# A change to a kernel

A Trainium2 kernel in Tile. Each change is traced through the code before it is run; then its result is given, and at the end why.

## The inputs

From the reference program:

~~~python
D_MODEL = 1024
BATCH = 1
SEQ = 512
DEPTH = 1
RET_HEADS = 8
RET_DK = 64
RET_DV = 128
DN_HEADS = 8
DN_DK = 128
DN_DV = 128
CHUNK = 128
SHORT_CONV = 4
FFN_CONV = 3
D_FF = 2816
ROPE_BASE = 10000.0
EPS = 1e-6
GN_EPS = 1e-5
RET_QK = RET_HEADS * RET_DK
RET_V = RET_HEADS * RET_DV
DN_QK = DN_HEADS * DN_DK
DN_V = DN_HEADS * DN_DV
SPLITS = (RET_QK, RET_QK, RET_V, RET_V, DN_QK, DN_QK, DN_V, DN_V, DN_HEADS, DN_HEADS, D_MODEL, D_MODEL)
D_IN = sum(SPLITS)
DN_CONV_CH = 2 * DN_QK + DN_V
kernel_name = "retention_gated_deltanet_convffn_hybrid"
_drawn_inputs = setup_inputs
def setup_inputs(seed: int = 0) -> dict:
    key = jax.random.key(seed)
    ks = jax.random.split(key, 20)
    f32 = jnp.float32
    nrm = lambda k, shape, s: jax.random.normal(k, shape, f32) * s
    dt = jnp.exp(jax.random.uniform(ks[6], (DEPTH, DN_HEADS), f32, np.log(1e-3), np.log(1e-1)))
    return {
        "x": jax.random.normal(ks[0], (BATCH, SEQ, D_MODEL), f32),
        "g_mix": 1.0 + nrm(ks[1], (DEPTH, D_MODEL), 0.05),
        "w_in": nrm(ks[2], (DEPTH, D_MODEL, D_IN), D_MODEL ** -0.5),
        "ret_norm_g": 1.0 + nrm(ks[3], (DEPTH, RET_V), 0.05),
        "dn_conv_w": nrm(ks[4], (DEPTH, SHORT_CONV, DN_CONV_CH), SHORT_CONV ** -0.5),
        "dn_a_log": jnp.log(jax.random.uniform(ks[5], (DEPTH, DN_HEADS), f32, 1.0, 16.0)),
        "dn_dt_bias": dt + jnp.log(-jnp.expm1(-dt)),
        "dn_norm_g": 1.0 + nrm(ks[7], (DEPTH, DN_DV), 0.05),
        "w_ret_br": nrm(ks[8], (DEPTH, RET_V, D_MODEL), RET_V ** -0.5),
        "w_dn_br": nrm(ks[9], (DEPTH, DN_V, D_MODEL), DN_V ** -0.5),
        "w_o": nrm(ks[10], (DEPTH, D_MODEL, D_MODEL), D_MODEL ** -0.5),
        "g_ffn": 1.0 + nrm(ks[11], (DEPTH, D_MODEL), 0.05),
        "w_up": nrm(ks[12], (DEPTH, D_MODEL, 2 * D_FF), D_MODEL ** -0.5),
        "ffn_conv_w": nrm(ks[13], (DEPTH, FFN_CONV, 2 * D_FF), FFN_CONV ** -0.5),
        "ffn_conv_b": nrm(ks[14], (DEPTH, 2 * D_FF), 0.01),
        "w_down": nrm(ks[15], (DEPTH, D_FF, D_MODEL), D_FF ** -0.5),
        "g_final": 1.0 + nrm(ks[16], (D_MODEL,), 0.05),
    }
def setup_inputs(seed=0):
    import zlib
    import numpy as np
    out = dict(_drawn_inputs(seed))
    spreads = {}
    factors = {'ret_norm_g': 3.634, 'dn_norm_g': 3.374, 'ffn_conv_b': 8.0}
    for name, (base, spread) in spreads.items():
        noise = np.random.default_rng([zlib.crc32(name.encode()), seed]).standard_normal(out[name].shape)
        drawn = base * np.exp(spread * noise) if base else spread * noise
        out[name] = __import__('jax').numpy.asarray(drawn.astype(out[name].dtype))
    for name, factor in factors.items():
        out[name] = (out[name] * factor).astype(out[name].dtype)
    return out
~~~

## The kernel

This version passes the check below. Parts that the changes do not touch are left out, as marked.

~~~python
import heapq
import math
from contextlib import ExitStack
import numpy as np
import concourse.bacc as bacc
import concourse.bass as bass
import concourse.tile as tile
from concourse import bass_utils, mybir
F32 = mybir.dt.float32
F32R = mybir.dt.float32r
AF = mybir.ActivationFunctionType
ALU = mybir.AluOpType
# ... lines 13 to 15 left out
P = 128
T = 512
D = 1024
NT = T // P
KT = D // P
H = 8
# ... lines 22 to 29 left out
P_GM, P_BA, P_CW, P_RG, P_DG, P_FW, P_FB, P_GF, P_N = 0, 8, 136, 232, 240, 241, 373, 417, 425
C_ID, C_U, C_QD, C_VD, C_GC, C_RC, C_RS, C_N = 0, 128, 256, 768, 776, 780, 1036, 1292
NK = NF // 2
HK = KT // 2
OUT, DOWN = 4, 5
INNER = (HK, HK, HK, HK, HK, NK)
OUT_ORDER = (0, 5, 2, 3, 4, 1, 6)
PRODUCTS = (("w11", "B11"), ("w12", "B21"), ("s2", "T2"), ("s1", "T1"), ("s3", "T3"), ("s4", "B22"), ("w22", "T4"))
WD = {"w11": 0, "w12": 1, "w21": 2, "w22": 3}
SUMS = (("s1", "w21", "w22"), ("s3", "w11", "w21"), ("s2", "w11", "s1"), ("s4", "w12", "s2"))
# ... lines 40 to 61 left out
class Order:
    HOP = 0.3
    def __init__(self):
# ... lines 65 to 70 left out
        self.done = None
    def issue(self, engine, us, banks=()):
        at = self.clock if self.now is None else self.now
        at = max(at, self.free.get(engine, 0.0))
        for b in banks:
            at = max([at, *(t + self.HOP for e, t in self.banks.get(b, {}).items() if e != engine)])
        self.done = self.free[engine] = at + us
        for b in banks:
            self.banks.setdefault(b, {})[engine] = self.done
    def product(self, us):
        self.clock += us
        self.done = self.clock
    def spawn(self, gen, after=0.0):
        self.n += 1
        heapq.heappush(self.tasks, ((self.clock if self.now is None else self.now) + after, self.n, gen))
    def poll(self):
        while self.tasks and self.tasks[0][0] <= self.clock:
            at, _, gen = heapq.heappop(self.tasks)
            self.now, self.done = at, None
            try:
                more = next(gen) or 0.0
                at = (at if self.done is None else self.done + self.HOP) + more
# ... lines 93 to 97 left out
    def hold(self, cond):
        while not cond():
            self.clock = max(self.clock, self.tasks[0][0])
            self.poll()
TABLES = (AF.Exp, AF.Silu, AF.Sigmoid)
# ... lines 103 to 129 left out
            if self.name == "vec" and any(a.tensor.name == self.last for a in aps):
# ... lines 131 to 163 left out
def body(nc, tc, ctx, io):
    sp = nc.sync
    order = Order()
    spawn, poll, hold = order.spawn, order.poll, order.hold
    vec = Engine(order, "vec", nc.vector, vec_cost)
# ... lines 169 to 171 left out
    const = ctx.enter_context(tc.tile_pool(name="const", bufs=1))
    heap = ctx.enter_context(tc.tile_pool(name="heap", bufs=1))
    wp = ctx.enter_context(tc.tile_pool(name="wp", bufs=1))
# ... lines 175 to 178 left out
    small = mix.enter_context(tc.tile_pool(name="small", bufs=1))
    late = []
    HEAP, HEAP2, RAWB, WB = 63, 16, 4, 4
    def S(name, dt=F32):
        return heap.tile([P, T], dt, name=name, tag="s", bufs=HEAP)
    def S2(name, dt=F32):
        return late[0].tile([P, T], dt, name=name, tag="s2", bufs=HEAP2)
    def s4(name, n=4, bufs=16):
        return mini.tile([P, n], F32, name=name, tag=f"n{n}", bufs=bufs)
    def PS(name):
        return psp.tile([P, T], F32, name=name, tag="ps")
    def v3(ap, n=4):
        return ap.rearrange("p (n f) -> p n f", n=n)
    def bc(ap, f=P):
        return ap.unsqueeze(2).to_broadcast([ap.shape[0], ap.shape[1], f])
    def ck(n, f=P):
        return slice(n * f, (n + 1) * f)
    PW = 0.6
    raws, ready = {}, {}
    count = dict(fetch=0, split=0, take=0, plain=0)
    free = [1]
    def fetch():
        while count["fetch"] < len(BLOCKS) and free[0]:
            free[0] -= 1
            i = count["fetch"]
            count["fetch"] += 1
            b = BLOCKS[i]
            n = 512 * b[4] if b[0] == "q" else D
            raw = wp.tile([P, n], F32, name="wraw", tag="wraw", bufs=RAWB)
            if b[0] == "q":
                sp.dma_start(raw, quarter(b[1], b[2])[:, 1024 * b[3]:1024 * b[3] + n])
            else:
                sp.dma_start(raw, io["w"][count["plain"]])
                count["plain"] += 1
            raws[i] = raw
    sums = {(s, n): dram.tile([P, 512 * INNER[s] + 64], F32, name=f"{n}_{s}") for s in range(DOWN + 1) for n, _, _ in SUMS}
    def quarter(s, name):
# ... lines 216 to 218 left out
        return (io["wd"] if s == DOWN else io["wm"][s])[WD[name]]
    made = set()
    def presum(ss, parts):
        todo, late = [], []
        for s in ss:
            steps = [(s, name, i, q) for add in (1, 2) for name, *src in SUMS for i in range(parts) for q in (src[add - 1],)]
# ... lines 225 to 227 left out
        for s, name, i, q, add in todo + late:
# ... lines 229 to 234 left out
    def pace():
        tick = const.tile([P, 1], F32, name="tick", tag="tick", bufs=2)
        tock = const.tile([P, 1], F32, name="tock", tag="tock", bufs=2)
        act.copy(tick, ones[:, :1])
        pool.tensor_scalar(tock, tick, 1.0, None, ALU.mult)
    def presums(todo, *times):
        for start, end, n in times:
            for i in range(n):
                while order.clock < start + (end - start) * i / n:
# ... lines 244 to 248 left out
    def weights():
        i = count["split"]
        if i == len(BLOCKS):
            return
        count["split"] += 1
        while i not in raws:
            yield 0.3
        raw = raws.pop(i)
        n = raw.shape[1]
        hi = wp.tile([P, n], F32R, name="whi", tag="whi", bufs=WB)
        act.copy(hi, raw)
        yield
        if BLOCKS[i][1] == "w_up":
            end = order.clock + 6.0
            while order.free.get("vec", 0.0) > order.now + 0.8 and order.now < end:
                yield 0.3
        lo = wp.tile([P, n], F32R, name="wlo", tag="wlo", bufs=WB)
        vec.tensor_tensor(lo, raw, hi.bitcast(F32), ALU.subtract)
        yield
        ready[i] = (hi, lo)
        free[0] += 1
        fetch()
    def take(kind):
        i = count["take"]
        count["take"] += 1
        assert BLOCKS[i][0] == kind
        hold(lambda: i in ready)
        hi, lo = ready.pop(i)
        n = 8 if kind == "c" else hi.shape[1] // 512
        return v3(hi, n), v3(lo, n)
    def used():
        spawn(weights(), 0.1)
    def mm3(ps, whi, wlo, xhi, xlo, start, stop):
# ... lines 282 to 292 stand in the diff
        return ps
    def dense_c_halves(x, names, ready_half, order_=(0, 1)):
        ws, pss = [], [PS(n) for n in names]
        for hf in order_:
            c = ck(hf, 256)
            for i, ps in enumerate(pss):
                if hf == order_[0]:
                    ws.append(take("c"))
                for k in range(KT):
                    hold(lambda: ready_half(hf, k))
                    mm3(ps[:, c], ws[i][0][:, k], ws[i][1][:, k], x[0][k][:, c], x[1][k][:, c], k == 0, k == KT - 1)
                    poll()
# ... lines 305 to 307 left out
    def dense_r(pss, x, k0=0, nb=4, last=KT, done=None, groups=(range(NT),), tail=1):
        blocks = {}
        parts = [ps if isinstance(ps, list) else [(slice(0, T), ps)] for ps in pss]
        def block(i, ts, part=None):
            if i not in blocks:
                blocks[i] = take("r")
            whi, wlo = blocks[i]
            hold(lambda: all(x(k0 + 2 * i + kk, t) for t in ts for kk in range(2)))
            for t in ts:
                for kk in range(2):
                    k = k0 + 2 * i + kk
                    for c, ps in parts[t] if part is None else (part,):
                        mm3(ps, *x(k, t), whi[:, kk, c], wlo[:, kk, c], k == 0, k == last - 1)
                        poll()
        for ts in groups:
            for i in range(nb - tail):
                block(i, ts)
                if ts is groups[-1]:
                    used()
            for t in ts:
                for n, part in enumerate(parts[t]):
                    for i in range(nb - tail, nb):
                        block(i, (t,), part)
                        if ts is groups[-1] and t == ts[-1] and n == len(parts[t]) - 1:
                            used()
                    spawn(done(t, *part))
    def product(p, opnd, nk, accs, tail=0):
# ... lines 335 to 337 left out
        def block(i, t, c, ps, first):
# ... lines 339 to 341 left out
            for kk in range(whi.shape[1]):
                k = 2 * i + kk
                hold(lambda: opnd(name, k, t))
# ... lines 345 to 350 left out
        for i in range(nb - tail):
            for t in range(2):
                for c, ps, first, _ in accs[t]:
                    block(i, t, c, ps, first)
            used()
        for t in range(2):
            for n, (c, ps, first, then) in enumerate(accs[t]):
# ... lines 358 to 361 left out
                spawn(then, 0.1 if tail else 0.1 + 0.7 * t)
    def by_half(x):
        def get(name, k, t):
            return (name, k) in x and tuple(a[:, ck(t)] for a in x[name, k])
# ... lines 366 to 368 left out
    def combine(raw, k, nk, y, z):
        b11, b12 = halves(raw[k])
        b21, b22 = halves(raw[k + nk])
        (t3, t1), (t2, t4) = halves(y), halves(z)
        vec.tensor_tensor(t3, b22, b12, ALU.subtract)
        vec.scalar_tensor_tensor(t2, t3, -1.0, b11, ALU.mult, ALU.subtract)
        vec.tensor_tensor(t1, b11, b12, ALU.subtract)
        vec.scalar_tensor_tensor(t4, t2, -1.0, b21, ALU.mult, ALU.subtract)
    full = slice(0, T)
    cst = const.tile([P, 256], F32, name="cst")
    cst2 = small.tile([P, C_N - 256], F32, name="cst2")
    prm = const.tile([P, P_N], F32, name="prm")
    ident = cst[:, C_ID:C_ID + P]
    umask = cst[:, C_U:C_U + P]
    ones = const.tile([P, P], F32, name="ones")
    vec.memset(ones, 1.0)
    mhalf = const.tile([P, 4], F32, name="mhalf")
    vec.memset(mhalf, -0.5)
    def rsqrt(out, ms):
        pool.tensor_tensor(out, ms, mhalf[:, :out.shape[1]], ALU.pow)
    def load_rows(src, n, S=S):
        g = [S(f"{n}{i}") for i in range(2)]
        for i in range(2):
            sp.dma_start(g[i], src[ck(i, T)].partition_broadcast(P))
        return g
    def row_scale(ssq, out):
        r = s4("rs", 1)
# ... lines 396 to 398 left out
    def split(dst_hi, dst_lo, src, scale=None):
        if scale is None:
            act.copy(dst_hi, src)
            yield
            vec.tensor_tensor(dst_lo, src, dst_hi.bitcast(F32), ALU.subtract)
        else:
            act.activation(dst_hi, src, AF.Identity, scale=scale)
            yield
            vec.scalar_tensor_tensor(dst_lo, src, scale, dst_hi.bitcast(F32), ALU.mult, ALU.subtract)
        yield
    def transpose4(src, name):
        pt = PS(name)
        for n in range(NT):
            pe.transpose(pt[:, ck(n)], src[:, ck(n)], ident)
        return pt
    xv = io["x"].rearrange("(t p) d -> t p d", p=P)
# ... lines 415 to 468 stand in the diff
        yield
        diag = S("diag")
        vec.tensor_tensor(v3(diag), ident.unsqueeze(1).to_broadcast([P, NT, P]), bc(rr), ALU.mult)
        yield
        pss = PS("pss")
        pe.matmul(pss, ones, diag, start=True, stop=True)
        yield
        R = S("R")
# ... lines 477 to 492 stand in the diff
        free[0] += RAWB - 3
        fetch()
# ... lines 495 to 501 stand in the diff
    def first_split(i, n):
        c = ck(n, T)
        yield from split(first_w[i][0][:, c], first_w[i][1][:, c], first_raw[i][:, c])
        first_ready.add((i, n))
# ... lines 506 to 517 stand in the diff
        return const.tile([P, H, NT], F32, name=name)
    def flat(a):
        return a.rearrange("p h n -> p (h n)")
    beta, G, nG, eG, egl, ekd = (hn(n) for n in ("beta", "G", "nG", "eG", "egl", "ekd"))
    g_dram = dram.tile([32, P], F32, name="g_dram")
    e_dram = dram.tile([32, P], F32, name="e_dram")
    have = set()
    def decays(pba):
        while not scale:
            yield 0.3
        ba_c = S("ba_c")
        vec.tensor_tensor(ba_c[:32], pba[:32], scale[0][:32], ALU.mult)
        two = const.tile([32, 16], F32, name="two")
        vec.tensor_tensor(two, ident[:32, :16], ident[:32, 16:32], ALU.add)
        yield
        pbt = PS("pbt")
        for t in range(NT):
            pe.matmul(pbt[:, ck(t, 16)], ba_c[:32, ck(t)], two, start=True, stop=True)
        ba = const.tile([P, NT, 16], F32, name="ba")
        e = const.tile([P, NT, 16], F32, name="e")
        ea = const.tile([P, H], F32, name="ea")
        yield
        vec.tensor_copy(ba, pbt[:, :64].rearrange("p (t c) -> p t c", c=16))
        vec.tensor_tensor(ba[:, :, 8:], ba[:, :, 8:], dtb.unsqueeze(1).to_broadcast([P, NT, H]), ALU.add)
        vec.scalar_tensor_tensor(e, ba, -1.0, ba, ALU.mult, ALU.min)
        yield
        act.activation(e, e, AF.Exp)
        act.activation(ea, alog, AF.Exp)
# ... lines 546 to 557 left out
        vec.scalar_tensor_tensor(pl, ba[:, :, 8:], 0.0, pl, ALU.max, ALU.add)
        gneg = hn("gneg")
        vec.scalar_tensor_tensor(gneg.rearrange("p h n -> p n h"), pl, -1.0,
                                 ea.unsqueeze(1).to_broadcast([P, NT, H]), ALU.mult, ALU.mult)
        num, den = t48("num"), t48("den")
        vec.scalar_tensor_tensor(num, ba[:, :, :8], 0.0, e[:, :, :8], ALU.is_ge, ALU.max)
# ... lines 564 to 567 left out
        pg = PS("pg")
        pe.matmul(pg[:, :32], umask, flat(gneg), start=True, stop=True)
        pe.matmul(pg[:, 32:64], ones, flat(gneg), start=True, stop=True)
# ... lines 571 to 575 left out
        vec.tensor_tensor(ekd, gl, G, ALU.subtract)
# ... lines 577 to 581 left out
        pgt = PS("pgt")
# ... lines 583 to 585 left out
        gt = const.tile([32, 2 * P], F32, name="gt")
        vec.tensor_copy(gt, pgt[:32, :2 * P])
        sp.dma_start(g_dram, gt[:, :P])
        sp.dma_start(e_dram, gt[:, P:])
        have.add("G")
    em, egb = {}, {}
    def row_of(d, h):
        return d[4 * h:4 * h + 4, :].rearrange("n f -> (n f)").partition_broadcast(P)
    def decay_tiles(hs):
        while "G" not in have:
            yield 0.3
        for h in hs:
            while h >= GH and "o" not in heads[h - GH]["got"]:
# ... lines 599 to 601 left out
    def decay_tile(h):
        gb = S(f"gb{h}")
        sp.dma_start(gb, row_of(g_dram, h))
# ... lines 605 to 607 left out
        act.activation(gb, gb, AF.Exp, scale=-1.0)
        yield
        em[h] = gb
    def conv_silu(ps, ci, name):
        w = prm[:, P_CW + 4 * ci:P_CW + 4 * ci + 4]
        acc = S(name)
        act.activation(acc, ps, AF.Identity, scale=w[:, 3:4])
        yield
        for j in (2, 1, 0):
            s = 3 - j
            vec.scalar_tensor_tensor(acc[:, s:], ps[:, :T - s], w[:, j:j + 1], acc[:, s:], ALU.mult, ALU.add)
        yield
        act.activation(acc, acc, AF.Silu)
# ... lines 621 to 638 left out
    heads = [dict(h=h, got=set()) for h in range(H)]
    keys = [0]
    def k_front(hd, ps):
        h = hd["h"]
        kT = hd["kT"] = yield from conv_silu(ps, 8 + h, f"k{h}")
        while h >= GH and "o" not in heads[h - GH]["got"]:
# ... lines 645 to 648 left out
        pkk = PS("pkk")
# ... lines 650 to 654 left out
        ssk = s4("ssk")
        for n in range(NT):
            act.activation(A[:, ck(n)], pkt[:, ck(n)], AF.Square, accum_out=ssk[:, n:n + 1])
        while "G" not in have:
            yield 0.3
        for n in range(NT):
            act.activation(ktok[:, ck(n)], pkt[:, ck(n)], AF.Identity, scale=ekd[:, h, n:n + 1])
        yield -0.9
        vec.tensor_scalar(ssk, ssk, EPS, None, ALU.add)
        rk = s4("rk")
# ... lines 665 to 667 left out
        while h not in em:
# ... lines 669 to 677 left out
        pool.affine_select(v3(em[h]), v3(em[h]), [[0, NT], [1, P]], ALU.is_ge, 0.0, base=0, channel_multiplier=-1)
        hd["c1"], hd["c2"] = c1, c2
        yield
        for b in range(4):
            sp.dma_start(a_dram[h // GH][b, h % GH].rearrange("n i j -> i n j"), v3(A)[R32[b], :, R32[b]])
        hd["got"].add("k")
    def row_decay(h):
        gb = S(f"egb{h}")
        sp.dma_start(gb, row_of(e_dram, h))
        return gb
    def q_front(hd, ps):
        h = hd["h"]
        gb = row_decay(h) if "G" in have else None
        qT = hd["qT"] = yield from conv_silu(ps, h, f"q{h}")
# ... lines 692 to 694 left out
        ssq = s4("ssqq")
# ... lines 696 to 700 left out
        rq = s4("rq")
# ... lines 702 to 706 left out
        while "k" not in hd["got"]:
# ... lines 708 to 710 left out
        pqk = PS("pqk")
# ... lines 712 to 719 left out
    def v_front(hd, ps):
        vT = yield from conv_silu(ps, 16 + hd["h"], f"v{hd['h']}")
        while "k" not in hd["got"]:
# ... lines 723 to 727 left out
        for n in range(NT):
            act.activation(hd["vtok"][:, ck(n)], pvt[:, ck(n)], AF.Identity, scale=hd["c1"][:, n:n + 1])
        hd["got"].add("v")
    def solve(g):
        group = heads[g * GH:(g + 1) * GH]
        while not all("k" in hd["got"] for hd in group):
            yield 0.3
        while g > 0 and not all("o" in hd["got"] for hd in heads[(g - 1) * GH:g * GH]):
# ... lines 736 to 738 left out
        for i in range(2):
            sp.dma_start(sa[i][:NP], adv[:, :, ck(i, 16)])
# ... lines 741 to 745 left out
        for j in range(31):
            shp = [NP, j + 1, 31 - j]
            a = sa[j // 16][:NP, j + 1:, j % 16].unsqueeze(1).to_broadcast(shp)
            tv, xv_ = v3(tmp[:NP, :(j + 1) * (31 - j)], j + 1), xx[:NP, :j + 1, j + 1:]
            vec.tensor_tensor(tv, a, xx[:NP, :j + 1, j:j + 1].to_broadcast(shp), ALU.mult)
            vec.tensor_tensor(xv_, xv_, tv, ALU.subtract)
            yield
        sp.dma_start(x_dram[g].rearrange("b h n i j -> (b h n) (i j)"), xx[:NP].rearrange("p a b -> p (a b)"))
        for b in range(4):
            sp.dma_start(tt_all[R32[b], :, R32[b]], x_dram[g][b].rearrange("h n j i -> j (h n) i"))
        yield 13.5
        spawn(solve_up(group))
    def solve_up(group):
        tt, ta, R = tt_all, ta_all, R32
        A = [v3(hd["A"])[:, n] for hd in group for n in range(NT)]
        for b, c in ((0, 0), (1, 1), (2, 0)):
            vec.transpose(ta[R[b], :, ck(c, 32)], tt[R[b], :, R[b]])
        pm = PS("pm0")
# ... lines 764 to 772 left out
        pm = PS("pm1")
# ... lines 774 to 778 left out
        act.copy(tt[R[0], :, R[1]], v3(pm[:32], NS))
        act.copy(tt[R[2], :, R[3]], v3(pm[R[1]], NS))
        vec.transpose(ta[R[1], :, :32], v3(pm[:32], NS))
# ... lines 782 to 784 left out
        pm = PS("pm2")
# ... lines 786 to 789 left out
        act.copy(ta[64:, half:], ta[:64, half:])
# ... lines 791 to 794 left out
        pms = [PS("pm3") for _ in range(2)]
# ... lines 796 to 799 left out
        for i, pm in enumerate(pms):
            act.copy(tt[:64, ck(i, half), 64:], v3(pm[:64], half))
# ... lines 802 to 806 left out
    def scan(pair, i):
        while not all({"q", "v"} <= hd["got"] for hd in pair):
# ... lines 809 to 811 left out
        ssqo = [s4("ssqo") for _ in E]
        st = [None for _ in E]
        for n in range(NT):
            c = ck(n)
            ps = v3(PS("psc"))
            qa, qb = [ps[:, 2 * e] for e in E], [ps[:, 2 * e + 1] for e in E]
            R = [hd["vtok"][:, c] for hd in pair]
            if n > 0:
# ... lines 820 to 822 left out
                R = [small.tile([P, P], F32, name="R", tag="R", bufs=4) for _ in E]
# ... lines 824 to 829 left out
            vn = [small.tile([P, P], F32, name="vn", tag="vn", bufs=4) for _ in E]
            for e in E:
                act.copy(vn[e], qb[e])
# ... lines 833 to 849 left out
            for e, hd in enumerate(pair):
                act.activation(o[e][:, c], qa[e], AF.Identity, scale=hd["rqs"][:, n:n + 1])
                spawn(scan_ssq(o[e][:, c], ssqo[e][:, n:n + 1]), 0.4)
            yield
        for e, hd in enumerate(pair):
            spawn(scan_end(hd, o[e], ssqo[e]), 0.8 + 0.8 * e)
    def scan_end(hd, o, ssqo):
        h = hd["h"]
        ms = s4("mso")
        vec.tensor_scalar(ms, ssqo, 1.0 / P, EPS, ALU.mult, ALU.add)
        r = s4("ro")
        yield
        rsqrt(r, ms)
        yield
        vec.tensor_tensor(v3(o), v3(o), bc(r), ALU.mult)
# ... lines 865 to 867 left out
        yield
        d = S(f"doT{h}")
        act.activation(d, pt, AF.Identity, scale=prm[:, P_DG:P_DG + 1])
        doT[h] = d
    def scan_ssq(o, ssq):
        junk = small.tile([P, P], F32, name="junk", tag="junk", bufs=1)
        act.activation(junk, o, AF.Square, accum_out=ssq)
        yield
    rc = cst2[:, C_RC - 256:C_RC].rearrange("p (t c) -> p t c", t=NT)
    rs = cst2[:, C_RS - 256:C_RS].rearrange("p (t c) -> p t c", t=NT)
    qdec = cst2[:, C_QD - 256:C_QD - 256 + T]
    vdec = cst2[:, C_VD - 256:C_VD - 248]
# ... lines 880 to 885 stand in the diff
        x, y = S(name), S("roty")
        v, yv = hv(ps), hv(y)
        vec.tensor_tensor(hv(x), v, rc[:, t].unsqueeze(1).to_broadcast([P, 8, 64]), ALU.mult)
        vec.tensor_tensor(yv[:, :, :32], v[:, :, 32:], rs[:, t, :32].unsqueeze(1).to_broadcast([P, 8, 32]), ALU.mult)
        vec.tensor_tensor(yv[:, :, 32:], v[:, :, :32], rs[:, t, 32:].unsqueeze(1).to_broadcast([P, 8, 32]), ALU.mult)
        vec.tensor_tensor(x, x, y, ALU.add)
        return x
    def rq_front(t, _, ps):
        x = rotary(ps, t, "qrot")
        yield PW
        pt = transpose4(x, "prqT")
        yield
        q = S(f"rqT{t}")
        vec.tensor_tensor(q, pt, qdec, ALU.mult)
        rqT[t] = v3(q)
    def rk_front(t, _, ps):
        x = rotary(ps, t, f"krot{t}")
        yield PW
        pt = transpose4(x, "prkT")
        yield
        k = S(f"rkT{t}")
        act.copy(k, pt)
        rkT[t], krot[t] = v3(k), v3(x)
# ... lines 909 to 915 stand in the diff
    roT = {}
    states = {}
    normed = []
    E64 = [ck(e, 64) for e in range(2)]
    def ret_scores(hp):
        pss = [PS("prs") for _ in range(2)]
        for n in range(NT):
            for r, ps in zip(E64, pss):
                pe.matmul(ps[:, ck(n)], rkT[n][r, hp], rqT[n][r, hp], start=True, stop=True)
        pk = PS("pkv")
        for n in range(NT - 1):
# ... lines 927 to 931 left out
        sTs = [S("sT") for _ in range(2)]
        for sT, ps in zip(sTs, pss):
            vec.tensor_tensor(v3(sT), v3(ps), umask.unsqueeze(1).to_broadcast([P, NT, P]), ALU.mult)
        return sTs, pk
    def ret_state(hp, pk):
        sts = states[hp]
        for n in range(NT - 1):
# ... lines 939 to 944 left out
            act.activation(st, st, AF.Identity, scale=gch[:, hp:hp + 1])
            sts.append(st)
            yield
    def ret_out(hp, sTs):
        pos = [PS("pro") for _ in range(2)]
# ... lines 950 to 964 left out
    def ret_norm(h, po):
# ... lines 966 to 971 left out
        rr, var = s4("rgn"), s4("rvar")
        vec.tensor_scalar(var, mv[:, :, 1], GN_EPS, None, ALU.add)
        yield
        rsqrt(rr, var)
        yield
        ro = S("ro")
        for n in range(NT):
            vec.tensor_scalar(ro[:, ck(n)], po[:, ck(n)], mv[:, n, 0:1], rr[:, n:n + 1], ALU.subtract, ALU.mult)
        yield PW
        normed.append(h)
# ... lines 982 to 984 left out
        act.activation(d, pt, AF.Identity, scale=prm[:, P_RG + h:P_RG + h + 1])
        roT[h] = d
    def ret_back():
        while any(a is None for a in (*rqT, *rkT, *(b for a in rv for b in a))):
            yield 0.3
        for hp in range(4):
            while "up" not in heads[GH - 1]["got"] or len(normed) < 2 * hp or keys[0]:
                yield 0.3
            yield 1.5
            sTs, pk = yield from ret_scores(hp)
            yield from ret_state(hp, pk)
            spawn(ret_out(hp, sTs))
            yield 8.0
    pba = PS("pba")
    def first_blocks():
        pss = [PS(n) for n in ("pk", "pq")]
        ws = [tuple(v3(a, KT) for a in w) for w in first_w]
        for k in range(KT):
            hold(lambda: k in g_ready)
            for i, ps in enumerate(pss):
# ... lines 1005 to 1015 stand in the diff
        while not scale:
            yield 0.3
        x = S("scaled")
        vec.tensor_tensor(x, ps, scale[0], ALU.mult)
        yield
        yield from front(hd, x)
    spawn(decay_tiles(range(GH)))
    def dn_front(g):
# ... lines 1024 to 1038 stand in the diff
    u_opnd, d_opnd, r_opnd = ({} for _ in range(3))
    sums_of = {}
    def combine_c(raw, x, c):
        y, z = S(f"{x}y{c}"), S(f"{x}z{c}")
        combine(raw, c, HK, y, z)
# ... lines 1044 to 1050 stand in the diff
        vec.tensor_tensor(sz, sz, src.pop(c), ALU.mult)
        raw[c] = sz
        yield
# ... lines 1054 to 1067 stand in the diff
        for (name, k), h, l in zip(names, halves(hi), halves(lo)):
            opnd[name, k] = h, l
    def part_of(opnd, name, k, src):
        hi, lo = halves(S("o", F32R))
        yield from split(hi, lo, src)
        opnd[name, k] = hi, lo
    now = [-1]
    def operands_c(opnd, raw, x, gap, since):
        if raw:
            for c in range(HK):
                while now[0] < since[0] or c not in raw:
                    yield 0.5
                spawn(part_of(opnd, "B11", c, raw[c][:, ck(0, 256)]))
                yield gap
            for c in range(HK):
                while now[0] < since[1] or c + HK not in raw:
                    yield 0.5
                spawn(parts_of(opnd, (("B21", c), ("B22", c)), raw[c + HK]))
                combine_c(raw, x, c)
                yield gap
        names = ("T3", "T1"), ("T2", "T4")
        for n, i in enumerate((1, 0)):
            for c in range(HK):
                while (x, c) not in sums_of or now[0] < since[2 + n]:
                    yield 0.5
                spawn(parts_of(opnd, [(name, c) for name in names[i]], sums_of[x, c][i]))
                yield gap
    def late_sums():
        while "up" not in heads[GH]["got"]:
            yield 0.5
        c = order.clock
        yield from presums(todo, (c, c + 68.0, 8), (c + 85.0, c + 85.0, 1))
    for src, raw, x in ((roT, rr_, "r"), (doT, dd, "d")):
        if x == "d":
# ... lines 1102 to 1108 stand in the diff
    spawn(all_operands())
    spawn(operands_c(r_opnd, rr_, "r", 2.0, (14, 15, 16, 17)))
    gates = [{}, {}]
    merged = {}
    o_raw, o_opnd = {}, {}
    def o_get(name, k, t):
        return (name, t) in o_opnd and tuple(a[:, ck(k)] for a in o_opnd[name, t])
    o_now = [-1]
    o_since = {"T3": 2, "B21": 3, "T4": 4}
    def o_split(name, t, src):
        while o_now[0] < o_since.get(name, -1):
            yield 0.5
        hi, lo = S(f"m{name}", F32R), S(f"m{name}", F32R)
        yield from split(hi, lo, src)
        o_opnd[name, t] = hi, lo
    def m_out(t, i, r):
# ... lines 1125 to 1129 left out
        act.copy(m, pt)
# ... lines 1131 to 1133 left out
        if name == "B12":
            t3 = S("mt3")
            vec.tensor_tensor(t3, o_raw["B22", half], m, ALU.subtract)
            t2 = o_raw["T2", half] = S("mt2")
            vec.scalar_tensor_tensor(t2, t3, -1.0, o_raw["B11", half], ALU.mult, ALU.subtract)
            spawn(o_split("T2", half, t2), 0.2)
            yield 0.5
            t1 = S("mt1")
            vec.tensor_tensor(t1, o_raw["B11", half], m, ALU.subtract)
            spawn(o_split("T1", half, t1), 0.2)
            spawn(o_split("T3", half, t3), 0.2)
        elif name == "B21":
            while o_now[0] < 3:
                yield 0.5
            t4 = S("mt4")
            vec.scalar_tensor_tensor(t4, o_raw["T2", half], -1.0, m, ALU.mult, ALU.subtract)
# ... lines 1150 to 1158 stand in the diff
        g = gates[s - 2].pop((t, i))
        if ps is None:
            vec.tensor_tensor(r, r, g, ALU.mult)
        else:
            vec.scalar_tensor_tensor(r, ps, -1.0, g, ALU.mult, ALU.mult)
        if s == 2:
            merged[t, i] = r
            return
        vec.tensor_tensor(r, r, merged.pop((t, i)), ALU.add)
        yield
        yield from m_out(t, i, r)
    def matrix(s, opnd):
        res = {}
        end = branch_end if s >= 2 else gate_end
        def copied(t, i, ps, sign=1.0):
            r = res[t, i] = (S2 if s % 2 else S)(f"res{s}")
            act.activation(r, ps, AF.Identity, scale=sign)
            yield
        def ended(t, i, ps, op):
# ... lines 1178 to 1180 left out
            yield from end(s, t, i, r, None)
        def only(t, i, ps):
            yield from end(s, t, i, (S2 if s % 2 else S)(f"res{s}"), ps)
        def prod(p, accs, tail=0):
            now[0] = len(PRODUCTS) * s + p
            product(p, by_half(opnd), HK, accs, tail)
        A, C = ([PS("py") for _ in range(2)] for _ in range(2))
# ... lines 1188 to 1190 left out
        E = [PS("py") for _ in range(2)]
        prod(3, [[(full, E[t], True, copied(2 + t, 1, E[t], -1.0))] for t in range(2)])
        prod(4, [[(full, A[t], False, ended(2 + t, 1, A[t], ALU.subtract))] for t in range(2)])
        prod(5, [[(full, E[t], False, ended(2 + t, 0, E[t], ALU.add))] for t in range(2)])
        prod(6, [[(full, A[t], False, only(t, 1, A[t]))] for t in range(2)], tail=1)
    matrix(0, u_opnd)
    hold(lambda: len(normed) == H and all("o" in hd["got"] for hd in heads))
    mix.close()
    late.append(ctx.enter_context(tc.tile_pool(name="heap2", bufs=1, reuse_waits="tile")))
    h1 = [[None] * 2 for _ in range(NT)]
    for s, opnd in ((1, u_opnd), (2, d_opnd), (3, r_opnd)):
        if s == 3:
            for t in range(NT):
                for i in range(2):
                    h1[t][i] = S(f"h1_{t}{i}")
                    sp.dma_start(h1[t][i], xv[t, :, ck(i, T)])
        matrix(s, opnd)
    u2hi = [S(f"u2hi{k}", F32R) for k in range(KT)]
    u2lo = [S(f"u2lo{k}", F32R) for k in range(KT)]
    ssqs = [s4("ssq1", 2) for _ in range(NT)]
    def o_into(t, i, ps, op, last=False):
# ... lines 1212 to 1216 left out
        act.activation(junk, h1[t][i], AF.Square, scale=1.0 / 32.0, accum_out=ssqs[t][:, i:i + 1])
# ... lines 1218 to 1220 left out
        rr = s4("rr", 1)
        yield from row_scale(ssqs[t], rr)
        yield
        for i2 in range(2):
            xs = S("hs")
            if i2:
                vec.tensor_scalar(xs, h1[t][i2], rr, None, ALU.mult)
            else:
                act.activation(xs, h1[t][i2], AF.Identity, scale=rr)
            spawn(u2_out(t, i2, xs), 0.6 * (i2 + 1))
    u2_ready = set()
# ... lines 1232 to 1237 left out
    def u2_split(t, k, ps):
        yield from split(u2hi[k][:, ck(t)], u2lo[k][:, ck(t)], ps, prm[:, P_GF + k:P_GF + k + 1])
        u2_ready.add((t, k))
    def fourth(t, ps):
        yield from o_into(2 + t, 1, ps, ALU.subtract)
        yield from o_into(2 + t, 0, ps, ALU.add, True)
    def bank():
        return [PS("po") for _ in range(2)]
    def o_product(p, accs, tail=0):
        o_now[0] += 1
        product(p, o_get, HK, accs, tail)
# ... lines 1249 to 1255 left out
    o_product(4, [[(full, A[t], False, o_into(2 + t, 1, A[t], ALU.subtract, True))] for t in range(2)], tail=2)
    C = bank()
    o_product(1, [[(full, C[t], True, o_into(t, 0, C[t], ALU.add, True))] for t in range(2)])
    o_product(6, [[(full, A[t], False, o_into(t, 1, A[t], ALU.subtract, True))] for t in range(2)], tail=2)
    u2 = (u2hi, u2lo)
    spawn(presums(presum((DOWN,), 4), (order.clock, order.clock + 200.0, 32)))
    def ffn_conv(ps, ci):
        w = prm[:, P_FW + 3 * ci:P_FW + 3 * ci + 3]
        acc = S2("acc")
        act.activation(acc, ps, AF.Identity, scale=w[:, 2:3], bias=prm[:, P_FB + ci:P_FB + ci + 1])
        yield
        for j in (1, 0):
            s = 2 - j
            vec.scalar_tensor_tensor(acc[:, s:], ps[:, :T - s], w[:, j:j + 1], acc[:, s:], ALU.mult, ALU.add)
# ... lines 1270 to 1273 left out
    def operand(name, k, src):
        x = S(f"{name}{k}", F32R)
        hi, lo = x[:, ck(0, 256)], x[:, ck(1, 256)]
        yield from split(hi, lo, src)
# ... lines 1278 to 1285 left out
    def ffn_a(j, ps):
        a = yield from ffn_conv(ps, j)
        act.activation(a, a, AF.Silu)
        gate[j] = a
        yield
    def ffn_b(j, ps):
        b = yield from ffn_conv(ps, NF + j)
        while j not in gate:
# ... lines 1294 to 1298 left out
        if j < NK:
            yield from operand("B11", j, r[:, ck(0, 256)])
# ... lines 1301 to 1309 left out
    spawn(ffn_b(1, dense_c(u2, "pb")))
    for j in range(2, NF):
        spawn(ffn_a(j, dense_c(u2, "pa")))
        spawn(ffn_b(j, dense_c(u2, "pb")))
    gfin = load_rows(io["g_final"], "gfin")
    ov = io["out"].rearrange("(t p) d -> t p d", p=P)
    ssqf = [s4("ssqf", 3) for _ in range(NT)]
# ... lines 1317 to 1319 left out
    def operands():
        for p, (_, name) in enumerate(PRODUCTS):
            if name == "B11":
                continue
            while at[0] < p - 1:
                yield 0.5
            for k in range(NK):
                while (name, k) not in act_raw:
# ... lines 1328 to 1331 left out
    def into(t, i, ps, op, c=slice(0, T), last=False):
# ... lines 1333 to 1341 left out
        act.activation(junk[:, c], hh[:, c], AF.Square, scale=1.0 / 32.0, accum_out=ssqf[t][:, n:n + 1])
        vec.tensor_tensor(g[:, c], hh[:, c], gfin[i][:, c], ALU.mult)
        yield
        sm = s4("sm", 1)
# ... lines 1346 to 1350 left out
        done[t] += c.stop - c.start
        if done[t] < D:
            return
        yield
        rr = s4("rr", 1)
        rsqrt(rr, sm)
        yield
        o = hg[t, 1 - i]
        act.activation(o, o, AF.Identity, scale=rr)
        vec.tensor_scalar(g, g, rr, None, ALU.mult)
        for k in (1 - i, i):
            sp.dma_start(ov[t, :, ck(k, T)], hg[t, k])
    done = [0] * NT
# ... lines 1364 to 1366 left out
    A, C, E = ([PS("pd") for _ in range(2)] for _ in range(3))
# ... lines 1368 to 1370 left out
    down(3, [[(full, E[t], True, into(2 + t, 1, E[t], ALU.subtract))] for t in range(2)])
    def fifth(t):
        yield from into(2 + t, 1, A[t], ALU.subtract, last=True)
        if t == 1:
            yield from into(1, 1, A[1], ALU.subtract)
    down(4, [[(full, A[t], False, fifth(t))] for t in range(2)])
    down(5, [[(full, E[t], False, into(2 + t, 0, E[t], ALU.add, last=True))] for t in range(2)])
    F = [PS("pd") for _ in range(2)]
    cs = [ck(n, 256) for n in range(2)]
    down(6, [[(full, A[0], False, into(0, 1, A[0], ALU.subtract, last=True))],
             [(c, f[:, :256], True, into(1, 1, f[:, :256], ALU.subtract, c, last=True)) for c, f in zip(cs, F)]],
         tail=4)
    hold(lambda: not order.tasks)
def constants():
# ... lines 1385 to 1389 left out
    gamma = 1.0 - 2.0 ** (-5.0 - np.arange(H, dtype=f8))
# ... lines 1391 to 1395 left out
    c[:, C_VD:C_VD + H] = gamma[None, :] ** -(idx[:, None] + 1.0)
    inv = (np.float32(10000.0) ** (-np.arange(0, RDK, 2, dtype=np.float32) / np.float32(RDK))).astype(np.float32)
    ang = (np.arange(T, dtype=np.float32)[:, None] * inv[None, :]).astype(f8)
# ... lines 1399 to 1403 left out
def pack_weights(ws):
    w = np.empty((len(PLAIN), P, D), np.float32)
    for i, b in enumerate(PLAIN):
        if b[0] == "c":
            m = ws[b[1]][:, b[2]:b[2] + P].reshape(KT, P, P)
# ... lines 1409 to 1416 left out
def pack_params(g_mix, g_ffn, dn_conv_w, ret_norm_g, dn_norm_g, ffn_conv_w, ffn_conv_b, w_in):
    p = np.empty((P, P_N), np.float32)
    p[:, P_GM:P_GM + 8] = g_mix.reshape(KT, P).T
    p[:, P_GF:P_GF + 8] = g_ffn.reshape(KT, P).T
    p[:, P_CW:P_CW + 96] = dn_conv_w.T.reshape(24, P, 4).transpose(1, 0, 2).reshape(P, 96)
    p[:, P_RG:P_RG + 8] = ret_norm_g.reshape(8, P).T
    p[:, P_DG] = dn_norm_g
    p[:, P_FW:P_FW + 132] = ffn_conv_w.T.reshape(44, P, 3).transpose(1, 0, 2).reshape(P, 132)
    p[:, P_FB:P_FB + 44] = ffn_conv_b.reshape(44, P).T
    p[:, P_BA:P_BA + P] = w_in[:, DB:DB + 16].reshape(KT, P, 16).transpose(1, 0, 2).reshape(P, P)
    return p
def kernel(**inputs):
# ... lines 1429 to 1445 left out
    io = {k: nc.dram_tensor(k, v.shape, F32, kind="ExternalInput").ap() for k, v in arrays.items()}
    io["out"] = nc.dram_tensor("out", (T, D), F32, kind="ExternalOutput").ap()
# ... lines 1448 to 1454 left out
~~~

## The check

Each version is built for the chip and then run in the instruction-level simulator with its race detector on. The run must end, and the outputs must be finite and agree with the reference within bounds. A version can fail by a data race, a semaphore race, a deadlock, NaN or inf, wrong values, a read of memory that it has not written, or a refusal by the build. The simulator fills memory that was never written with NaN and refuses most reads of bytes that still belong to an earlier tile. Tile gives a tile its slot at its first write; tiles of one tag take their slots in the order in which the code first writes them, while other ready work may be reordered; a deadlock over slots is found when the kernel is built. The race detector takes semaphore waits and drains, with what follows from them, as order. Queue order serves between TensorE's matmuls and transposes, except in the row-tile case below; on another engine it does not order a compute instruction's write after an earlier compute instruction's read, whatever the distance. It also counts as data races, when nothing orders them, two engines on one PSUM bank and 32-partition quadrant, reads included; two matmuls from different row tiles of one tiling mode into one bank and quadrant; and two Pool instructions in which different Q7 cores both read or both write the same 16 partitions, the cores being counted from each operand's start partition. A wait on an engine's compute instruction covers its earlier compute instructions. Most reads of SBUF or PSUM bytes last written under another tensor's name are refused, padding included.

## Change 1, to the kernel above

~~~diff
--- before.py
+++ after.py
@@ -282,11 +282,10 @@
         pe.matmul(ps, whi, xhi, start=start, stop=False)
         pe.matmul(ps, whi, xlo, start=False, stop=False)
         pe.matmul(ps, wlo, xhi, start=False, stop=stop)
-    def dense_c(x, name, ready=range(KT)):
+    def dense_c(x, name):
         whi, wlo = take("c")
         ps = PS(name)
         for k in range(KT):
-            hold(lambda: k in ready)
             mm3(ps, whi[:, k], wlo[:, k], x[0][k], x[1][k], k == 0, k == KT - 1)
             poll()
         used()
@@ -415,54 +414,66 @@
     xt = [S(f"xt{k}") for k in range(KT)]
     alog = const.tile([P, H], F32, name="alog")
     dtb = const.tile([P, H], F32, name="dtb")
-    sp.dma_start(prm[:, :P_CW], io["prm"][:, :P_CW])
     first_raw = [wp.tile([P, D], F32, name="wraw", tag="wraw", bufs=RAWB) for _ in range(2)]
     count["fetch"] = count["plain"] = 2
-    for k in range(KT):
-        sp.dma_start(xt[k], io["xt"][k])
-        if k in (0, 1, 3, 4):
-            i, c = (k % 3) % 2, ck(k // 3, T)
-            sp.dma_start(first_raw[i][:, c], io["w"][i, :, c])
-    sp.dma_start(cst[:, :P], io["cst"][:, :P])
-    sp.dma_start(prm[:, P_CW:], io["prm"][:, P_CW:])
-    fetch()
-    sp.dma_start(cst[:, P:], io["cst"][:, P:256])
-    sp.dma_start(alog, io["dn_a_log"].partition_broadcast(P))
-    sp.dma_start(dtb, io["dn_dt_bias"].partition_broadcast(P))
-    sp.dma_start(cst2, io["cst"][:, 256:])
+    def load_x(*ks):
+        for k in ks:
+            sp.dma_start(xt[k], io["xt"][k])
+    def load_w(i, n):
+        sp.dma_start(first_raw[i][:, ck(n, T)], io["w"][i, :, ck(n, T)])
+    def load_rest():
+        sp.dma_start(cst[:, :P], io["cst"][:, :P])
+        sp.dma_start(prm[:, P_CW:], io["prm"][:, P_CW:])
+        fetch()
+        sp.dma_start(cst[:, P:], io["cst"][:, P:256])
+        sp.dma_start(alog, io["dn_a_log"].partition_broadcast(P))
+        sp.dma_start(dtb, io["dn_dt_bias"].partition_broadcast(P))
+        sp.dma_start(cst2, io["cst"][:, 256:])
+    sp.dma_start(prm[:, :P_BA], io["prm"][:, :P_BA])
+    load_x(0)
+    load_w(0, 0)
+    load_w(1, 0)
+    load_x(1)
+    sp.dma_start(prm[:, P_BA:P_CW], io["prm"][:, P_BA:P_CW])
+    then = {0: (2, lambda: (load_x(2, 3), load_w(0, 1))), 1: (4, lambda: (load_x(4), load_w(1, 1), load_x(5))),
+            2: (6, lambda: (load_x(6, 7), load_rest()))}
     warm = PS("warm")
-    for _ in range(13):
+    for _ in range(10):
         pe.matmul(warm[:, :P], ones, ones, start=True, stop=True)
     order.clock = 0.0
     ghi = [S(f"ghi{k}", F32R) for k in range(KT)]
     glo = [S(f"glo{k}", F32R) for k in range(KT)]
     gx = (ghi, glo)
-    uhi = [S(f"uhi{k}", F32R) for k in range(KT)]
-    ulo = [S(f"ulo{k}", F32R) for k in range(KT)]
-    u = (uhi, ulo)
-    g_ready, u_ready = set(), set()
-    scale = []
-    squares = []
+    g_ready, squares = set(), []
+    scale, row_scale_, minus = [], [], []
     def g_split(k):
         act.activation(ghi[k], xt[k], AF.Identity, scale=prm[:, P_GM + k:P_GM + k + 1])
+        if k in then:
+            tile_, load = then[k]
+            act.copy(xt[tile_][:, :1], ones[:, :1])
+            load()
+        yield
+        vec.scalar_tensor_tensor(glo[k], xt[k], prm[:, P_GM + k:P_GM + k + 1], ghi[k].bitcast(F32), ALU.mult, ALU.subtract)
+        yield
+        g_ready.add(k)
+        spawn(square(k), 0.6)
+    def square(k):
         sq = S("sq")
         act.activation(sq, xt[k], AF.Square, scale=1.0 / 32.0)
-        yield -0.5
-        vec.scalar_tensor_tensor(glo[k], xt[k], prm[:, P_GM + k:P_GM + k + 1], ghi[k].bitcast(F32), ALU.mult, ALU.subtract)
-        yield
-        g_ready.add(k)
+        yield
         squares.append(sq)
-        if k:
+        if len(squares) > 1:
             vec.tensor_tensor(squares[0], squares[0], sq, ALU.add)
             yield
-        if k == KT - 1:
+        if len(squares) == KT:
             yield from row_scales(squares[0])
     def row_scales(total):
         pss = PS("pss")
         for t in range(NT):
             pe.matmul(pss[:, t:t + 1], total[:, ck(t)], ones[:, :1], start=True, stop=True)
         yield
-        ms, rr = s4("msx"), s4("rrx")
+        ms = s4("msx")
+        rr, nrr = (const.tile([P, NT], F32, name=n) for n in ("rrx", "nrrx"))
         vec.tensor_scalar(ms, pss[:, :NT], EPS, None, ALU.add)
         yield
         rsqrt(rr, ms)
@@ -477,16 +488,11 @@
         act.copy(R, pss)
         yield
         scale.append(R)
-        for k in range(KT):
-            spawn(u_make(k))
-            yield 0.7
-    def u_make(k):
-        vec.scalar_tensor_tensor(xt[k], xt[k], prm[:, P_GM + k:P_GM + k + 1], scale[0], ALU.mult, ALU.mult)
-        yield
-        yield from split(uhi[k], ulo[k], xt[k])
-        u_ready.add(k)
+        vec.tensor_scalar(nrr, rr, -1.0, None, ALU.mult)
+        row_scale_.append(rr)
+        minus.append(nrr)
     for k in range(KT):
-        spawn(g_split(k), (3.9, 5.4, 6.8, 7.5, 9.0, 10.4, 11.1, 11.8)[k])
+        spawn(g_split(k), (3.7, 6.1, 6.9, 7.7, 9.0, 10.4, 11.1, 11.8)[k])
     def fetch_more():
         while "G" not in have:
             yield 0.5
@@ -495,7 +501,10 @@
         yield
     spawn(fetch_more(), 12.0)
     ba_w = const.tile([P, KT, 32], F32R, name="ba_w")
-    spawn(split(ba_w[:, :, :16], ba_w[:, :, 16:], v3(prm[:, P_BA:P_BA + P], KT)), 3.5)
+    def ba_split():
+        yield from split(ba_w[:, :, :16], ba_w[:, :, 16:], v3(prm[:, P_BA:P_BA + P], KT))
+        first_ready.add("ba")
+    spawn(ba_split(), 6.3)
     first_w = [tuple(wp.tile([P, D], F32R, name=f"w{n}", tag=f"w{n}", bufs=WB) for n in ("hi", "lo")) for _ in range(2)]
     first_ready = set()
     count["split"] = count["take"] = 2
@@ -506,12 +515,12 @@
         if n:
             free[0] += 1
             fetch()
-    for (i, n), at_ in {(0, 0): 4.6, (1, 0): 6.1, (0, 1): 8.2, (1, 1): 9.7}.items():
+    for (i, n), at_ in {(0, 0): 4.5, (1, 0): 5.3, (0, 1): 9.0, (1, 1): 10.0}.items():
         spawn(first_split(i, n), at_)
     for i in range(2, WB):
         spawn(weights(), (16.0, 18.0)[i - 2])
-    def u_tile(k, t):
-        return uhi[k][:, ck(t)], ulo[k][:, ck(t)]
+    def g_tile(k, t):
+        return ghi[k][:, ck(t)], glo[k][:, ck(t)]
     def t48(name):
         return const.tile([P, NT, H], F32, name=name)
     def hn(name):
@@ -880,6 +889,15 @@
     gch = cst2[:, C_GC - 256:C_GC - 252]
     rqT, rkT, krot = [None] * NT, [None] * NT, [None] * NT
     rv = [[None, None] for _ in range(NT)]
+    def ret_tables():
+        while not minus:
+            yield 0.3
+        yield 8.0
+        for tab in (rc, rs):
+            vec.tensor_tensor(tab, tab, bc(row_scale_[0], 64), ALU.mult)
+        vec.tensor_tensor(vdr, vdec.unsqueeze(1).to_broadcast([P, NT, H]), bc(row_scale_[0], H), ALU.mult)
+    vdr = const.tile([P, NT, H], F32, name="vdr")
+    spawn(ret_tables(), 20.0)
     def rotary(ps, t, name):
         def hv(a):
             return a.rearrange("p (h c) -> p h c", c=64)
@@ -909,7 +927,7 @@
     def rv_front(c):
         def done(t, _, ps):
             v = S(f"rv{t}{c}")
-            vec.tensor_tensor(v3(v), v3(ps), bc(vdec[:, 4 * c:4 * c + 4]), ALU.mult)
+            vec.tensor_tensor(v3(v), v3(ps), bc(vdr[:, t, 4 * c:4 * c + 4]), ALU.mult)
             rv[t][c] = v
             yield
         return done
@@ -1005,11 +1023,12 @@
                 hold(lambda: (i, k // 4) in first_ready)
                 mm3(ps, ws[i][0][:, k], ws[i][1][:, k], ghi[k], glo[k], k == 0, k == KT - 1)
                 poll()
+            hold(lambda: "ba" in first_ready)
             for j, x in enumerate(gx):
                 pe.matmul(pba[:32], ba_w[:, k], x[k], start=(k + j == 0), stop=(k + j == KT))
             poll()
         for i in range(2):
-            spawn(weights(), 2.5 + 2.5 * i)
+            spawn(weights(), 0.1 + 8.0 * i)
         spawn(decays(pba), 0.2)
         return pss
     def scaled(front, hd, ps):
@@ -1024,15 +1043,13 @@
         for hd in heads[g * GH:(g + 1) * GH]:
             done = first_blocks() if hd["h"] == 0 else []
             for i, (f, n) in enumerate(((k_front, "pk"), (q_front, "pq"), (v_front, "pv"))):
-                raw = hd["h"] < 2
-                ps = done[i] if i < len(done) else dense_c(gx, n) if raw else dense_c(u, n, u_ready)
-                spawn(scaled(f, hd, ps) if raw else f(hd, ps))
+                spawn(scaled(f, hd, done[i] if i < len(done) else dense_c(gx, n)))
         spawn(solve(g))
     dn_front(0)
     for front in (rq_front, rk_front, rv_front(0), rv_front(1)):
         if front is rk_front:
             spawn(decay_tiles(range(GH, H)), 75.0)
-        dense_r([PS("pr") for _ in range(NT)], u_tile, done=front)
+        dense_r([PS("pr") for _ in range(NT)], g_tile, done=front)
     spawn(ret_back())
     dn_front(1)
     dd, rr_, uu = ({} for _ in range(3))
@@ -1044,7 +1061,9 @@
         sums_of[x, c] = y, z
     def gate_out(ps, c, src, raw, x):
         sz = S(f"{x}{c}")
-        act.activation(sz, ps, AF.Silu)
+        vec.tensor_tensor(sz, ps, scale[0], ALU.mult)
+        yield
+        act.activation(sz, sz, AF.Silu)
         while c not in src:
             yield 0.3
         yield
@@ -1054,14 +1073,14 @@
     def u_raw():
         for k in (0, 4, 1, 5, 2, 6, 3, 7):
             uu[k] = S(f"ur{k}")
-            vec.tensor_tensor(uu[k], uhi[k].bitcast(F32), ulo[k].bitcast(F32), ALU.add)
+            vec.tensor_tensor(uu[k], ghi[k].bitcast(F32), glo[k].bitcast(F32), ALU.add)
             yield 3.0
             if k >= HK:
                 combine_c(uu, "u", k - HK)
                 yield 1.0
     for k in range(HK):
         for i, (j, t) in (("B11", (0, 0)), ("B21", (1, 0)), ("B22", (1, 1))):
-            u_opnd[i, k] = tuple(a[k + HK * j][:, ck(t, 256)] for a in u)
+            u_opnd[i, k] = tuple(a[k + HK * j][:, ck(t, 256)] for a in gx)
     def parts_of(opnd, names, src):
         hi, lo = S("oh", F32R), S("ol", F32R)
         yield from split(hi, lo, src)
@@ -1102,7 +1121,7 @@
             spawn(u_raw(), 8.0)
             spawn(late_sums())
         for c in range(8):
-            spawn(gate_out(dense_c(u, "pz"), c, src, raw, x))
+            spawn(gate_out(dense_c(gx, "pz"), c, src, raw, x))
     def all_operands():
         yield from operands_c(u_opnd, None, "u", 1.2, (0, 0, 0, 0))
         yield from operands_c(d_opnd, dd, "d", 2.0, (8, 9, 12, 13))
@@ -1150,9 +1169,9 @@
             spawn(o_split("T4", half, t4), 0.2)
     def gate_end(s, t, i, r, ps):
         if ps is None:
-            act.activation(r, r, AF.Sigmoid)
+            act.activation(r, r, AF.Sigmoid, scale=row_scale_[0][:, t:t + 1])
         else:
-            act.activation(r, ps, AF.Sigmoid, scale=-1.0)
+            act.activation(r, ps, AF.Sigmoid, scale=minus[0][:, t:t + 1])
         gates[s][t, i] = r
         yield
     def branch_end(s, t, i, r, ps):
~~~

### Trace

1. Hunks in order.
- `dense_c`: drops the `ready` argument and its `hold`. Touches no memory.
- Loads: `prm` is loaded in three parts (`:P_BA`, `P_BA:P_CW`, `P_CW:`). `xt[2..7]`, the second weight halves and `load_rest` move into the table `then`. Warm-up goes from 13 to 10 matmuls.
- `uhi`, `ulo`, `u_make` are removed (16 tiles of tag "s"). `g_split` gains `act.copy(xt[tile_][:, :1], ones[:, :1])` and `load()`. Squares move to `square(k)`.
- `rr`, `nrr` become `const` tiles [128, 4], published in `row_scale_` and `minus`.
- Spawn times change. `ba_split` adds the flag "ba".
- `u_tile` becomes `g_tile`.
- `ret_tables` scales `rc`, `rs` in place and writes `vdr` [128, 4, 8]. `rv_front` reads `vdr`.
- `first_blocks` holds on "ba". All heads go through `scaled`.
- `gate_out` multiplies by `scale[0]` before Silu. `u_raw`, `u_opnd` and the "pz" products use `gx`. `gate_end` scales by `row_scale_[0]` or `minus[0]`.

2. Does the marker copy damage `xt`? For k = 0, 1, 2 it writes 1.0 into column 0 of `xt[2]`, `xt[4]`, `xt[6]`. `load()` then issues `sp.dma_start(xt[k], ...)` over the whole tile. This is a write after a write on one tile, which Tile orders by semaphore, so the DMA's data lands last and the column is restored.

3. Is each `xt[k]` load traced before its read? The first steps of `g_split` fall at 3.7, 6.1, 6.9, 7.7, 9.0, 10.4, 11.1, 11.8 for k = 0..7, and the heap pops them in that order.
- k = 0 (3.7) loads `xt[2]`, `xt[3]`, `load_w(0, 1)`. They are read at 6.9, 7.7 and by `first_split(0, 1)` at 9.0.
- k = 1 (6.1) loads `xt[4]`, `xt[5]`, `load_w(1, 1)`. They are read at 9.0, 10.4 and 10.0.
- k = 2 (6.9) loads `xt[6]`, `xt[7]`, read at 11.1 and 11.8.
Every writer precedes its reader.

4. `load_rest` runs at 6.9. What reads its tiles earlier? The g splits read `prm[:, 0:8]`, loaded first. `ba_split` at 6.3 reads `prm[:, 8:136]`, loaded in the prologue. `ident` is first read in `row_scales`, after the eighth square, so after 11.8. `alog` and `dtb` wait on `while not scale`. `fetch()` at 6.9 spends `free = [1]` on block 2, while `first_split` adds credits only at 9.0 and 10.0, so block order and the four "wraw" slots are kept. The moved loads are covered.

5. Squares. Each call appends `sq`, and when the length exceeds 1 it adds into `squares[0]` and yields. Could two calls both see `len(squares) == KT`? That needs the eighth append to land inside the seventh call's yield. Then both would run `row_scales`, producing equal values in a second pair of tiles, while the users take index 0. Could the total be short? Each add is issued in the same step as its append, so at length 8 all seven adds are traced. The sum is complete either way.

6. `hold(lambda: "ba" in first_ready)`: `first_ready` is bound after the spawn but before any poll, and `ba_split` is in the task heap, so the hold ends. `dense_c` without its hold reads `gx` only after `first_blocks` has held on all eight `g_ready` entries. `u2` callers used the default `range(KT)`, which was always true.

7. Is `ret_tables` traced before the first `rotary`? It needs `minus` (a few µs after the last square, about 18 to 20), starts at 20, then yields 8.0, so it runs near 28. `rq_front` is first spawned after `dn_front(0)` and most of one `dense_r`. `GH` and the cost functions are in left-out lines. `heads[GH]` and two calls of `dn_front` over 8 heads point to 4 heads, so 12 blocks of 24 matmuls of 512 columns. At about 0.2 µs each that is roughly 60 µs or more. The tables are scaled well before that, and Tile orders the in-place vector writes against the later reads. No flag guards this, so it rests on the clock margin.

8. Arithmetic of the retention path. `dense_r` with `g_tile(k, t)` as the stationary operand gives tokens of tile t on partitions. `rr[:, t]` comes from `pss[:, t:t+1]` = `total[:, ck(t)]` transposed times ones, so it is per token of tile t. `rc` is [128, 4, 64] and `bc(rr, 64)` is [128, 4, 64]. Rotary is linear, so scaling both tables scales q and k once. `vdr[:, t, 4c:4c+4]` is [128, 4], broadcast to [128, 4, 128] against `v3(ps)`. All SBUF inputs start at partition 0. Shapes and factors agree.

9. Feature-major outputs. `dense_c(gx, ...)` gives [features, 512 tokens], and `scale[0]` holds the per-token factor along the free axis. `gate_out` reads one PSUM input and one SBUF input on VectorE, then applies Silu in place. `scale` is filled long before. The result equals the old one up to rounding.

10. Gates: the Strassen product now works on unscaled rows. Does a sum mix tokens of different scale? `combine` forms `t1 = b11 - b12`, where the halves are tokens i and 256 + i. The intermediate products mix them, but the completed block is exactly g·W per token, so scaling at the end is valid. The index must be the true token tile. `ended(2 + t, ...)` passes 2 and 3, and `only(t, 1, ...)` passes 0 and 1 to `end`, so `[:, t:t + 1]` picks the correct column of four. The old `scale=-1.0` becomes `minus[0]`, which is -rr. The calls that finish block (t, 0) for t = 0, 1 are in left-out lines, and the keys `gates[s][t, i]` carry the same index. With x drawn from a unit normal, rr is near 1, so cancellation error does not grow. A [128, 1] SBUF pointer as `scale` is an operand form already on this engine (`scale=rr`), and the Trainium skill's page "ScalarE: Activation LUTs" states that scale may be a per-partition pointer. `rr` and `nrr` sit in `const`, which survives `mix.close()`.

11. Slots of tag "s" (63). Before, `uhi`/`ulo` held 16 slots through `matrix(1)`, while `ghi`/`glo` held 16 more until head 1. Now `ghi`/`glo` alone stay for that span. `xt` is released after the squares. `R` now lives until the last `gate_out`, which is one more slot, and each front holds one extra "scaled" tile until its convolution has read it. `gate_out` writes `sz` first at the same point as before. Could a slot cycle form? The early peak falls by 16. The later peak rises by one plus a few short-lived tiles whose readers need one further slot. The full count cannot be formed from the printed lines, and no cycle is visible in them. `xt[2]`, `xt[4]`, `xt[6]` get their slots at the marker copy, when the pool is nearly empty.

12. PSUM. In `scaled`, `ps` is read once by VectorE and then freed, and ScalarE reads `x` from SBUF. Tile serialises same-bank pairs of engines. New `const` space is under 200 bytes per partition.

13. Weighing. No printed line gives a certain fault. The remaining possibilities, in order, are a slot deadlock on tag "s" from the shifted schedule and `ret_tables` being traced late. The riskiest new access is the copy into `xt[tile_][:, :1]`, closed by `load()` on the next line, whose DMA overwrites the whole tile before any read. The version is expected to pass.

Verdict before the run: it passes the check (chance of passing: 77 in 100).

### Result

The version passed the check.

## Why change 1 passed

A near version read memory that it had not written, or went out of bounds:

~~~text
RuntimeError: Attempt to read data for sbuf tensor ba_w_153 (id: 39) accessed memory that's partially uninitialized
~~~

From that version to this one:

~~~diff
--- before.py
+++ after.py
@@ -502,5 +502,8 @@
     spawn(fetch_more(), 12.0)
     ba_w = const.tile([P, KT, 32], F32R, name="ba_w")
-    spawn(split(ba_w[:, :, :16], ba_w[:, :, 16:], v3(prm[:, P_BA:P_BA + P], KT)), 6.3)
+    def ba_split():
+        yield from split(ba_w[:, :, :16], ba_w[:, :, 16:], v3(prm[:, P_BA:P_BA + P], KT))
+        first_ready.add("ba")
+    spawn(ba_split(), 6.3)
     first_w = [tuple(wp.tile([P, D], F32R, name=f"w{n}", tag=f"w{n}", bufs=WB) for n in ("hi", "lo")) for _ in range(2)]
     first_ready = set()
@@ -1021,4 +1024,5 @@
                 mm3(ps, ws[i][0][:, k], ws[i][1][:, k], ghi[k], glo[k], k == 0, k == KT - 1)
                 poll()
+            hold(lambda: "ba" in first_ready)
             for j, x in enumerate(gx):
                 pe.matmul(pba[:32], ba_w[:, k], x[k], start=(k + j == 0), stop=(k + j == KT))
~~~

The weakest place was `ba_w`. `split` writes it in two steps with a `yield` between them: `act.copy` into `ba_w[:, :, :16]`, then `vec.tensor_tensor` into `ba_w[:, :, 16:]`. `pe.matmul(pba[:32], ba_w[:, k], ...)` reads all 32 columns.

The deciding rule comes from the code and the message: a step is traced only when `poll` reaches it, and a read traced before its write has no writer to wait on.

In the kernel before the change only the clock protected this matmul. The split was spawned at 3.5, and `first_blocks` could not reach the matmul before `first_split(1, 0)`, spawned at 6.1, had finished. The change moves the split to 6.3 and `first_split(1, 0)` to 5.3, which removes that margin.

The near version keeps 6.3 with no flag, and its run refused a read of `ba_w_153` as "partially uninitialized". The message names no instruction, but the only printed reader of `ba_w`, and the one that the repair holds back, is the matmul into `pba`, first reached at `k = 0`. The word "partially" fits a read traced after the copy of the first 16 columns and before the subtract into the last 16.

This version sets `first_ready.add("ba")` after `yield from split(...)` has issued both writes, and `hold(lambda: "ba" in first_ready)` polls until then before that matmul. No chip run is shown.

The trace in hindsight. The forecast was right. No step that the forecast rests on is false, but two details do not hold. Step 4 puts the credits of `first_split` at 9.0 and 10.0, while the code adds them only after both steps of its `split`, so later; its conclusion stands. Step 5 treats a second `row_scales` as harmless, yet `const` has `bufs=1`, so if tiles of one name share a tag, a second `rrx` would need the slot that later readers of the first still use. Steps 2 to 4 closed the moved loads, and step 6 touched the deciding line, but it asked only whether the "ba" hold ends, not which read it protects. Step 13 therefore ranked the marker copy into `xt` as riskiest and passed over the read of `ba_w`, which the near version shows failing without the hold. Step 7 rested on a guessed `GH` and left-out costs, step 10 on left-out product calls, step 11 on a slot count it could not form. The pass settles all three for this build in the simulator: `ret_tables` in time, gate indices right, no slot deadlock on tag "s".

To carry over. When a change moves the spawn time of a generator that writes a tile in several steps, find the tile's first reader and check that a flag set after the last write is held on before it. Spawn times alone stop protecting the read once their order shifts.
